# A change to a kernel

A Trainium2 kernel in raw Bass. Each change is traced through the code before it is run; then its result is given, and at the end why.

## The inputs

From the reference program:

~~~python
D_MODEL = 1024
BATCH = 1
SEQ = 1024
DEPTH = 1
GRID_W = 64
CTX_LEN = 256
N_HEADS = 8
N_KV_HEADS = 2
HEAD_DIM = 128
Q_PER_KV = N_HEADS // N_KV_HEADS
ATTN_WIDTH = N_HEADS * HEAD_DIM
KV_WIDTH = N_KV_HEADS * HEAD_DIM
WINDOW = 128
BLOCK = 128
ROPE_THETA = 10000.0
D_RNN = D_MODEL
N_LRU_BLOCKS = 16
LRU_BLOCK = D_RNN // N_LRU_BLOCKS
LRU_C = 8.0
LRU_CONV_W = 4
LRU_CONV_LEFT = 2
N_DIRS = 2
D_FF = 3 * D_MODEL
FFN_CONV_W = 3
N_MOD = 6
EPS = 1e-6
NEG_INF = -1e30
IN_SPLITS = (D_RNN, D_RNN, ATTN_WIDTH, KV_WIDTH, KV_WIDTH, D_MODEL, D_MODEL)
D_IN = sum(IN_SPLITS)
kernel_name = 'hybrid_rglru_swa_convffn_prefix_dit'
_drawn_inputs = setup_inputs
def setup_inputs(seed: int = 0) -> dict:
    key = jax.random.key(seed)
    ks = jax.random.split(key, 32)
    def nrm(k, shape, scale):
        return jax.random.normal(k, shape, jnp.float32) * scale
    u = jax.random.uniform(ks[14], (DEPTH, N_DIRS, D_RNN), jnp.float32, 0.9, 0.999)
    a0 = u ** (1.0 / LRU_C)
    return {
        'x': nrm(ks[0], (BATCH, SEQ, D_MODEL), 1.0),
        'c': nrm(ks[1], (BATCH, D_MODEL), 1.0),
        'ctx': nrm(ks[2], (BATCH, CTX_LEN, D_MODEL), 1.0),
        'c_ctx': nrm(ks[3], (D_MODEL,), 1.0),
        'w_mod': nrm(ks[4], (DEPTH, D_MODEL, N_MOD * D_MODEL), 0.5 * D_MODEL ** -0.5),
        'b_mod': nrm(ks[5], (DEPTH, N_MOD * D_MODEL), 0.02),
        'norm1_w': 1.0 + nrm(ks[6], (DEPTH, D_MODEL), 0.02),
        'w_in': nrm(ks[7], (DEPTH, D_MODEL, D_IN), D_MODEL ** -0.5),
        'lru_conv_w': nrm(ks[8], (DEPTH, LRU_CONV_W, D_RNN), LRU_CONV_W ** -0.5),
        'lru_conv_b': nrm(ks[9], (DEPTH, D_RNN), 0.02),
        'gate_a_w': nrm(ks[10], (DEPTH, N_DIRS, N_LRU_BLOCKS, LRU_BLOCK, LRU_BLOCK), LRU_BLOCK ** -0.5),
        'gate_a_b': nrm(ks[11], (DEPTH, N_DIRS, D_RNN), 0.02),
        'gate_x_w': nrm(ks[12], (DEPTH, N_DIRS, N_LRU_BLOCKS, LRU_BLOCK, LRU_BLOCK), LRU_BLOCK ** -0.5),
        'gate_x_b': nrm(ks[13], (DEPTH, N_DIRS, D_RNN), 0.02),
        'lru_lambda': jnp.log(a0) - jnp.log1p(-a0),
        'sink_logit': nrm(ks[15], (DEPTH, N_HEADS), 0.5),
        'w_o_rnn': nrm(ks[16], (DEPTH, D_RNN, D_MODEL), D_RNN ** -0.5),
        'w_o_attn': nrm(ks[17], (DEPTH, ATTN_WIDTH, D_MODEL), ATTN_WIDTH ** -0.5),
        'w_out': nrm(ks[18], (DEPTH, D_MODEL, D_MODEL), D_MODEL ** -0.5),
        'norm2_w': 1.0 + nrm(ks[19], (DEPTH, D_MODEL), 0.02),
        'w_up': nrm(ks[20], (DEPTH, D_MODEL, 2 * D_FF), D_MODEL ** -0.5),
        'ffn_conv_w': nrm(ks[21], (DEPTH, FFN_CONV_W, 2 * D_FF), FFN_CONV_W ** -0.5),
        'ffn_conv_b': nrm(ks[22], (DEPTH, 2 * D_FF), 0.02),
        'w_down': nrm(ks[23], (DEPTH, D_FF, D_MODEL), D_FF ** -0.5),
        'final_norm_w': 1.0 + nrm(ks[24], (D_MODEL,), 0.02),
    }
def setup_inputs(seed=0):
    import zlib
    import numpy as np
    out = dict(_drawn_inputs(seed))
    spreads = {}
    factors = {'ctx': 2.918,
     'norm1_w': 6.571,
     'gate_a_b': 21.744,
     'gate_x_b': 8.0,
     'sink_logit': 8.0,
     'norm2_w': 8.0,
     'ffn_conv_b': 8.0,
     'final_norm_w': 8.028}
    for name, (base, spread) in spreads.items():
        noise = np.random.default_rng([zlib.crc32(name.encode()), seed]).standard_normal(out[name].shape)
        drawn = base * np.exp(spread * noise) if base else spread * noise
        out[name] = __import__('jax').numpy.asarray(drawn.astype(out[name].dtype))
    for name, factor in factors.items():
        out[name] = (out[name] * factor).astype(out[name].dtype)
    return out
~~~

## The kernel

This version passes the check below. Parts that the changes do not touch are left out, as marked.

~~~python
import numpy as np
import concourse.bass as bass
from concourse import mybir
from contextlib import ExitStack
P = 128
D_MODEL, SEQ, CTX = 1024, 1024, 256
GRID_W, N_HEADS, HEAD_DIM, N_KV = 64, 8, 128, 2
Q_PER_KV = N_HEADS // N_KV
KV_WIDTH = N_KV * HEAD_DIM
D_FF = 3 * D_MODEL
LRU_C, N_MOD = 8.0, 6
EPS, NEG = 1e-6, -1e30
ROPE_THETA = 10000.0
KC = D_MODEL // P
XT = SEQ // P
TT = XT + CTX // P
ALL = CTX + SEQ
HALF = 512
FC = D_FF // P
KQ = KC // 2
NWP = FC - 2
PK = 6
PIECES = FC // PK
# ... lines 24 to 26 left out
COL_R, COL_RG, COL_Q = 0, D_MODEL, 2 * D_MODEL
# ... lines 28 to 30 left out
COL_GB = COL_GA + D_MODEL
C_LAM, C_N1, C_BMOD, C_LCW, C_LCB = 0, 16, 24, 72, 104
C_GAB, C_GXB, C_N2, C_FCB, C_C, C_CCTX = 112, 128, 144, 152, 200, 208
# ... lines 34 to 40 stand in the diff
    half = HEAD_DIM // 2
    inv = (np.float32(ROPE_THETA) ** (-np.arange(0, half, 2, dtype=np.float32) / np.float32(half))).astype(np.float32)
    row = np.repeat(np.arange(SEQ // GRID_W), GRID_W).astype(np.float32)
    col = np.tile(np.arange(GRID_W), SEQ // GRID_W).astype(np.float32)
    cos, sin = np.zeros((P, SEQ), np.float32), np.zeros((P, SEQ), np.float32)
    for axis, pos in enumerate((row, col)):
        ang = (pos[None, :] * inv[:, None]).astype(np.float32)
        for h in range(2):
            at = axis * half + h * (half // 2)
# ... lines 50 to 54 left out
    before = np.where(k >= q, 0.0, NEG).astype(np.float32)
    after = np.where(k <= q, 0.0, NEG).astype(np.float32)
    return np.stack([before, after], 1)
def build(nc, D, out):
    f32, f32r, bf16 = mybir.dt.float32, mybir.dt.float32r, mybir.dt.bfloat16
    ALU, ACT, AX = mybir.AluOpType, mybir.ActivationFunctionType, mybir.AxisListType
    ds = bass.ds
# ... lines 62 to 68 stand in the diff
    def sb(name, off, shape, dt=f32):
        at[name] = (off, off + (2 if dt == bf16 else 4) * int(np.prod(shape[1:])))
        assert at[name][1] <= 229368, name
        return nc.alloc_sbuf_tensor_at(name, shape, dt, offset=off)
# ... lines 73 to 81 left out
    pcol = const("pcol", [P, N_COL])
# ... lines 83 to 102 left out
    wst = [sb(f"wst{s}", RING + 4096 * s, [P, KC, P]) for s in range(2)]
    whi2 = sb("whi_both", RING + 8192, [P, 2, KC, P], f32r)
    wlo2 = sb("wlo_both", RING + 16384, [P, 2, KC, P], f32r)
    whi = [whi2[:, s, :, :] for s in range(2)]
    wlo = [wlo2[:, s, :, :] for s in range(2)]
    hx_hi = sb("hx_hi", HX, [P, KC, SEQ], f32r)
# ... lines 109 to 120 stand in the diff
    rstd_c = sb("rstd_c", B + 94208, [P, CTX])
# ... lines 122 to 124 left out
    junk = sb("junk", B + 111616, [P, D_MODEL])
    kf = [sb(f"kf{s}", (B + 90112, B)[s], [P, SEQ]) for s in range(N_KV)]
# ... lines 127 to 156 stand in the diff
    khi = sb("khi", B + 32768, [P, N_KV, ALL], f32r)
    klo = sb("klo", B + 43008, [P, N_KV, ALL], f32r)
    vf = sb("vf", B + 53248, [P, TT, KV_WIDTH])
# ... lines 160 to 222 left out
    with ctx:
        acc = [ctx.enter_context(nc.psum_tensor(f"acc{s}", [P, SEQ], f32)) for s in range(2)]
# ... lines 225 to 231 stand in the diff
        s_exp s_es s_rden n_act n_pool n_dve mask_b pt_full pt_hi_s pt_lo_s o_full o_read mg_hi mg_lo
        sqx_done ssx_done st_full st_root x1_half x1_part sq_last n2_a n2_hi n2_lo
        z_hi_s z_lo_s merged q_s v_s x1_head x1_last f_centre f_conv f_gelu passed_sp passed_pool dve_link kf_load ga_full ga_read""".split()
        S = {n: ctx.enter_context(nc.semaphore(n)) for n in names}
# ... lines 236 to 248 left out
        x_loaded = [ctx.enter_context(nc.semaphore(f"x_loaded{s}")) for s in range(KC)]
        wm_loaded = [ctx.enter_context(nc.semaphore(f"wm_loaded{s}")) for s in range(KC)]
        kw_loaded = [ctx.enter_context(nc.semaphore(f"kw_loaded{s}")) for s in range(N_KV)]
        w_loaded = [ctx.enter_context(nc.semaphore(f"w_loaded{s}")) for s in range(2)]
        acc_read = [ctx.enter_context(nc.semaphore(f"acc_read{s}")) for s in range(2)]
# ... lines 254 to 256 left out
        ga_stored = [ctx.enter_context(nc.semaphore(f"ga_stored{h}")) for h in range(2)]
# ... lines 258 to 265 stand in the diff
            if not isinstance(value, int) and (eng is nc.sync or eng is nc.gpsimd):
                eng.sem_inc(S["passed_sp" if eng is nc.sync else "passed_pool"], 1)
        def o_bank(t):
            return (acc[0][:, :], acc[1][:, :], gp[:, 0:SEQ], gp[:, SEQ:2 * SEQ])[t % 4]
        def full(eng, a0, per=0, i=0):
            wait(eng, S["acc_full"], a0 + 1 + per * i)
        def slot_read(eng, a0, per=0, i=0):
            wait(eng, acc_read[a0 % 2], a0 // 2 + 1 + per // 2 * i)
        def later(c, n):
            return not isinstance(c, int) or c >= n
        def pairs(eng, step):
# ... lines 277 to 279 left out
            with eng.Fori(2, KC // 2) as j:
# ... lines 281 to 293 stand in the diff
            step(1, 0, 2, (0, 1, 1))
# ... lines 295 to 315 left out
        def fac_source(e, f):
            gate, value = wup[e % 2]
# ... lines 318 to 336 left out
        def _(sp):
            sp.dma_start(silu[0][:, :], D["c"].to_broadcast([P, D_MODEL])).then_inc(S["c_loaded"], 16)
            sp.dma_start(silu[1][:, :], D["c_ctx"].rearrange("(o n) -> o n", o=1).to_broadcast([P, D_MODEL])).then_inc(S["c_loaded"], 16)
            sp.dma_start(pcol[:, :], D["columns"]).then_inc(S["par_loaded"], 16)
            sp.dma_start(sink[:, :], D["sink_logit"].to_broadcast([P, N_HEADS])).then_inc(S["par_loaded"], 16)
# ... lines 342 to 361 stand in the diff
                sp.dma_start(kraw[s][:, :, :], col(w_in, COL_K, s)).then_inc(kw_loaded[s], 16)
            for k in range(1, KC - 1):
                load_mod(k)
            sp.dma_start(craw[:, :, :], D["ctx_rows"]).then_inc(S["ctx_loaded"], 16)
            sp.wait_ge(S["kw_ready"], N_KV)
            load_mod(KC - 1)
            sp.dma_start(ident[:, :], D["ident"]).then_inc(S["late_loaded"], 16)
            sp.dma_start(masks[:, :, :], D["masks"]).then_inc(S["late_loaded"], 16)
            for n in range(2):
                load_w(col(w_in, COL_V, n), W_V + n)
            for n in range(2):
                load_w(col(w_in, COL_R, n), W_RC + n)
# ... lines 374 to 381 stand in the diff
                for b in range(2):
                    for q, name in ((0, "gate_a_w"), (2, "gate_x_w")):
                        src = D[name][0].rearrange("d n k m -> k n d m")
                        if isinstance(c, int):
                            blk = src[:, 2 * c + b, :, :]
                        else:
                            blk = src[:, ds(2 * c + b, 1), :, :].rearrange("k o d m -> k (o d) m")
# ... lines 389 to 402 stand in the diff
                slot_read(sp, A_S2 + s, 2, i)
                sp.dma_start(ra[s][:, :], ga_d.rearrange("k p n -> p k n")[:, ds(m, 1), :].rearrange("p o n -> p (o n)"))\
# ... lines 405 to 411 left out
            with sp.Fori(1, KC // 2) as i:
                for s in range(2):
                    load_w(col(w_or, P * s, 2 * i), W_S2 + 2 + s, per=2, i=i)
                    load_sg(2 * i + s, s, i)
# ... lines 416 to 421 stand in the diff
            sp.dma_start(kff[:, :, :], k_d.rearrange("h p n -> p h n")).then_inc(S["kf_load"], 16)
# ... lines 423 to 473 left out
            sp.wait_ge(S["w_ready"], W_S6 + 4)
# ... lines 475 to 478 left out
            def load_dn(n):
# ... lines 480 to 486 stand in the diff
            def up_step(e, i):
# ... lines 488 to 540 left out
        def _(pool):
            def ones_of(k):
                return ones[:, :].rearrange("p (o n) -> p o n", o=1).to_broadcast([P, k, P])
            def split_w(n0, kc=KC, last_use=None, per=0, i=0):
                s = n0 % 2
                wait(pool, w_loaded[s], 16 * (n0 // 2 + 1) + 16 * (per // 2) * i)
                if last_use is not None:
                    full(pool, last_use, per, i)
                nc.gpsimd.tensor_tensor(whi[s][:, 0:kc, :], wst[s][:, 0:kc, :], ones_of(kc), mult).then_inc(S["w_hi"], 1)
                pool.wait_ge(S["w_hi"], n0 + 1 + per * i)
                nc.gpsimd.tensor_tensor(wlo[s][:, 0:kc, :], wst[s][:, 0:kc, :], whi[s][:, 0:kc, :], sub)\
                    .then_inc(S["w_ready"], 1)
            nc.gpsimd.memset(ones[:, :], 1.0).then_inc(S["consts_set"], 1)
            nc.gpsimd.memset(epsc[:, :], EPS).then_inc(S["consts_set"], 1)
            def low_w(n):
                pool.wait_ge(S["w_hi"], n + 1)
                nc.gpsimd.tensor_tensor(wlo[n % 2][:, :, :], wst[n % 2][:, :, :], whi[n % 2][:, :, :], sub)\
                    .then_inc(S["w_ready"], 1)
            low_w(0)
            low_w(1)
            for s in range(N_KV):
                pool.wait_ge(S["kw_hi_s"], s + 1)
# ... lines 563 to 569 stand in the diff
                if not isinstance(c, int) or c > 0:
                    wait(pool, S["gate_full"], 4 * c)
                nc.gpsimd.tensor_tensor(ghi[:, :, :], gst[:, :, :], ones_of(4), mult).then_inc(S["g_hi_s"], 1)
                pool.wait_ge(S["g_hi_s"], c + 1)
                nc.gpsimd.tensor_tensor(glo[:, :, :], gst[:, :, :], ghi[:, :, :], sub).then_inc(S["g_ready"], 1)
            def gated_input(c, e):
                pool.wait_ge(S["gate_read"], 4 * c + 3)
                nc.gpsimd.tensor_tensor(si[0][:, :], si[0][:, :], xc[e][:, :], mult).then_inc(S["ix_done"], 1)
                pool.wait_ge(S["gate_read"], 4 * c + 4)
# ... lines 579 to 587 stand in the diff
            def chunk_step(i, e, j):
                if later(i, 2):
# ... lines 590 to 592 left out
                split_gates(i)
# ... lines 594 to 600 stand in the diff
            pool.wait_ge(S["w_ready"], W_S2 + 3)
            split_w(W_S2 + 3, last_use=A_S2 + 1)
# ... lines 603 to 668 left out
        def _(pe):
            mm = nc.tensor.matmul
            def three(out_ap, w_h, w_l, x_h, x_l, first, last):
                mm(out_ap, w_h, x_h, start=first, stop=False)
                mm(out_ap, w_h, x_l, start=False, stop=False)
                return mm(out_ap, w_l, x_h, start=False, stop=last)
            def weights(n0, per=0, i=0):
                pe.wait_ge(S["w_ready"], n0 + 1 + per * i)
            def slot_free(a0, per=0, i=0):
                slot_read(pe, a0 - 2, per, i)
            def half(a0, n0, h, x_h, x_l, kc=KC, width=HALF, paced=None):
                s = n0 % 2
                o = acc[a0 % 2][:, HALF * h:HALF * h + width]
                for k in range(kc):
                    if callable(paced):
                        paced(k)
                    elif paced is not None:
                        pe.wait_ge(S[paced], k + 1)
                    last = three(o, whi[s][:, k, :], wlo[s][:, k, :], x_h[:, k, HALF * h:HALF * h + width],
                                 x_l[:, k, HALF * h:HALF * h + width], k == 0, k == kc - 1)
                return last
# ... lines 690 to 747 left out
            last.then_inc(S["cx_full"], 1)
            pe.wait_ge(S["v_read"], 2)
            for kh in range(N_KV):
                o = gp[:, 2 * HALF + CTX * kh:2 * HALF + CTX * (kh + 1)]
# ... lines 752 to 769 stand in the diff
                    pe.wait_ge(S["xc_lo"], c + 1)
                if not (isinstance(c, int) and c == 0 and q == 0):
                    pe.wait_ge(S["gate_read"], 4 * c + q)
                for c0, c1 in ((0, 512), (512, 1024), (1024, ALL)):
                    x0 = c0 if q % 2 == 0 else (c0 + CTX) % ALL
                    x1 = x0 + c1 - c0
# ... lines 776 to 807 stand in the diff
                gate(KC - 1, 2 * j)
                weights(W_S2 + j)
# ... lines 810 to 812 left out
                half(A_S2 + j, W_S2 + j, 1, hx_hi, hx_lo).then_inc(S["acc_full"], 1)
            def branch_part(row, n0, k, h):
                part = slice(HALF * h, HALF * (h + 1))
# ... lines 816 to 1023 left out
        def _(act):
            def act_of(o, x, f, **kw):
                return nc.scalar.activation(o, x, f, **kw)
# ... lines 1027 to 1029 left out
            def high_w(n0, sem=None, value=0):
                act.wait_ge(w_loaded[n0 % 2], 16 * (n0 // 2 + 1))
                if sem is not None:
                    act.wait_ge(S[sem], value)
                act_of(whi[n0 % 2][:, :, :], wst[n0 % 2][:, :, :], ACT.Copy).then_inc(S["w_hi"], 1)
# ... lines 1035 to 1096 left out
            def lcw(t, c):
                return pcol[:, C_LCW + KC * t + c:C_LCW + KC * t + c + 1] if isinstance(c, int) else \
                    pcol[:, ds(c + (C_LCW + KC * t), 1)]
            def colat(tile, base, c):
                return tile[:, base + c:base + c + 1] if isinstance(c, int) else tile[:, ds(c + base, 1)]
# ... lines 1102 to 1108 left out
            act.wait_ge(S["v_read"], 4)
            act.dma_start(v_d[:, CTX // P:, :], vx[:, :, :]).then_inc(S["ksv_stored"], 16)
            act.wait_ge(S["cx_read"], 1)
            act.dma_start(v_d[:, 0:CTX // P, :], vctx[:, :, :]).then_inc(S["ksv_stored"], 16)
            act.wait_ge(S["cx_full"], 2)
# ... lines 1114 to 1146 stand in the diff
                d, is_r = q % 2, q < 2
# ... lines 1148 to 1150 left out
                dst, base = (sr[d], C_GAB) if is_r else (si[d], C_GXB)
# ... lines 1152 to 1171 left out
            def merge_gate_half(i, h):
                act.wait_ge(S["ga_full"], 2 * i - 3 + h)
                if later(i, 3):
                    act.wait_ge(ga_stored[h], 16 * (i - 2))
                act_of(sgh[h][:, :], gate_bank, ACT.Sigmoid).then_inc(S["ga_read"], 1)
                act.wait_ge(S["ga_read"], 2 * i - 3 + h)
                row = ga_d[i, :, HALF * h:HALF * (h + 1)] if isinstance(i, int) else \
                    ga_d.rearrange("k p n -> p k n")[:, ds(i, 1), HALF * h:HALF * (h + 1)].rearrange("p o n -> p (o n)")
                act.dma_start(row, sgh[h][:, :]).then_inc(ga_stored[h], 16)
# ... lines 1181 to 1216 left out
            act.wait_ge(S["w_ready"], W_S2 + 2)
            act_of(whi[W_S2 % 2][:, :, :], wst[W_S2 % 2][:, :, :], ACT.Copy).then_inc(S["w_hi"], 1)
            gate_sigmoid(KC - 1, 3)
            decays(KC - 1)
# ... lines 1221 to 1226 stand in the diff
            act.wait_ge(S["y_done"], 2 * KC)
# ... lines 1228 to 1351 left out
            for h in range(2):
# ... lines 1353 to 1356 left out
                part = slice(HALF * h, HALF * (h + 1))
                act_of(sqb[:, part], yq[:, KC - 1, part], ACT.Square).then_inc(S["sq_last"], 1)
            for h in range(2):
                part = slice(HALF * h, HALF * (h + 1))
# ... lines 1361 to 1366 left out
            for h in range(2):
                for k in range(KC):
                    act.wait_ge(S["n2_a"], KC * h + k + 1)
                    act_of(x_block[(k // KQ, h)][0][:, k % KQ, :], yq[:, k, HALF * h:HALF * (h + 1)], ACT.Identity,
                           bias=rest[:, 1, k:k + 1]).then_inc(S["n2_hi"], 1)
            def block_high(blk, src, sums):
                act.wait_ge(S["t_sum"], AT["t_sum"] + sums)
                act_of(blk[0][:, :, :], src, ACT.Copy).then_inc(S["t_hi"], 1)
            def plain_high(c):
                n0 = W_S6 + 2 + c
                act.wait_ge(w_loaded[c], 16 * (n0 // 2 + 1))
                act.wait_ge(S["plain_full"], AT["plain_full"] + c + 1)
                act_of(whi[c][:, :, :], wst[c][:, :, :], ACT.Copy).then_inc(S["w_hi"], 1)
            plain_high(0)
            plain_high(1)
            block_high(T2, t2f[:, :, :], 2 * KQ)
            block_high(T1, t1f[:, :, :], KQ)
            block_high(T3, t3f[:, :, :], 4 * KQ)
            def centre_of(p, src):
                act_of(ca[:, :], src, ACT.Identity, scale=conv_col(1, 0, p), bias=ffn_col(C_FCB, p)).then_inc(S["f_centre"], 1)
# ... lines 1387 to 1495 left out
        def _(dve):
            v = nc.vector
            links = [0]
            def link(ins):
                links[0] += 1
                ins.then_inc(S["dve_link"], 1)
                dve.wait_ge(S["dve_link"], links[0])
            def colat(tile, base, c):
                return tile[:, base + c:base + c + 1] if isinstance(c, int) else tile[:, ds(c + base, 1)]
# ... lines 1505 to 1526 left out
            def silu_row(e):
                dve.wait_ge(S["c_sig"], e + 1)
                v.tensor_tensor(silu[e][:, :], silu[e][:, :], sgm[e][:, :], mult).then_inc(S["silu_ready"], 1)
# ... lines 1530 to 1540 stand in the diff
                dve.wait_ge(S["mod_sum"], n + 2)
                bias = pcol[:, C_BMOD:C_BMOD + 2 * KC].rearrange("p (j k) -> p j k", j=2)
                v.tensor_tensor(mod[:, e, :, k:k + 1], msum[:, e, :, k:k + 1], bias[:, :, k:k + 1], add).then_inc(S["mod_add"], 1)
# ... lines 1544 to 1556 left out
                v.tensor_tensor(xsq[:, 2 * j + 1, :], xsq[:, 2 * j + 1, :], xsq[:, 2 * j, :], add).then_inc(S["sq_pair"], 1)
# ... lines 1558 to 1582 left out
                v.tensor_tensor(wlo[n % 2][:, :, :], wst[n % 2][:, :, :], whi[n % 2][:, :, :], sub).then_inc(S["w_ready"], 1)
# ... lines 1584 to 1590 left out
            def low_context(half):
                part = slice(KQ * half, KQ * (half + 1))
# ... lines 1593 to 1599 left out
            def taps(dst, src, n, w_at, last_sem, lk):
                for j, sh in ((0, -2), (1, -1), (3, 1)):
                    a, b = max(0, -sh), n - max(0, sh)
                    ins = v.scalar_tensor_tensor(out=dst(a, b), in0=src[:, a + sh:b + sh], scalar=w_at(j),
                                                 in1=dst(a, b), op0=mult, op1=add)
                    if j == 3:
                        ins.then_inc(last_sem, 1)
                    else:
                        lk(ins, j)
            def rotate_key(kh):
# ... lines 1610 to 1614 left out
                dve.wait_ge(k_swap[kh], 64)
# ... lines 1616 to 1638 stand in the diff
            def radicands(c):
# ... lines 1640 to 1644 left out
            def recur(c):
# ... lines 1646 to 1654 left out
                v.tensor_tensor(aa[0][:, CTX:], aa[0][:, CTX:], aa[1][:, 0:SEQ], add).then_inc(S["y_done"], 1)
# ... lines 1656 to 1673 stand in the diff
            recur(KC - 2)
            def low_row(c):
                dve.wait_ge(S["y_hi_s"], c + 1)
                v.tensor_tensor(r_lo[c][:, :], Y[:, c, :], r_hi[c][:, :], sub).then_inc(S["y_lo_s"], 1)
# ... lines 1678 to 1681 left out
            v.tensor_tensor(wlo[W_S2 % 2][:, :, :], wst[W_S2 % 2][:, :, :], whi[W_S2 % 2][:, :, :], sub).then_inc(S["w_ready"], 1)
# ... lines 1683 to 1780 left out
            def merge(m, s, i=0):
                slot_read(dve, A_S4 + 2 * s, 4, i)
                full(dve, A_S4 + 2 * s + 1, 4, i)
                v.tensor_tensor(sg[s][:, :], acc[0][:, :], sg[s][:, :], mult).then_inc(acc_read[0], 1)
                slot_read(dve, A_S4 + 2 * s + 1, 4, i)
# ... lines 1786 to 1792 stand in the diff
# ... lines 1793 to 1799 left out
            def rest_bias(a0, a1):
                bias = pcol[:, C_BMOD + 2 * KC:C_BMOD + 6 * KC].rearrange("p (a k) -> p a k", a=4)
# ... lines 1802 to 1804 left out
                v.tensor_tensor(crow[e][:, :], crow[e][:, :], csig[e][:, :], mult).then_inc(S["row_silu"], 1)
# ... lines 1806 to 1861 left out
            for h in range(2):
                part = slice(HALF * h, HALF * (h + 1))
# ... lines 1864 to 1880 left out
            for k in range(KQ):
                v.tensor_tensor(t1f[:, k, :], yq[:, k, HALF:SEQ], yq[:, k, 0:HALF], sub).then_inc(S["t_sum"], 1)
            def plain_low(c):
                dve.wait_ge(S["w_hi"], W_S6 + 2 + c + 1)
                v.tensor_tensor(wlo[c][:, :, :], wst[c][:, :, :], whi[c][:, :, :], sub).then_inc(S["w_ready"], 1)
            plain_low(0)
            for k in range(KQ):
                dve.wait_ge(S["t_sum"], AT["t_sum"] + k + 1)
                v.scalar_tensor_tensor(out=t2f[:, k, :], in0=yq[:, k + KQ, HALF:SEQ], scalar=rest[:, 1, k + KQ:k + KQ + 1],
                                       in1=t1f[:, k, :], op0=add, op1=sub).then_inc(S["t_sum"], 1)
# ... lines 1891 to 2052 left out
def columns(a):
    cols = np.zeros((P, N_COL), np.float32)
    for at_col, name in ((C_LAM, "lru_lambda"), (C_N1, "norm1_w"), (C_BMOD, "b_mod"), (C_LCW, "lru_conv_w"), (C_LCB, "lru_conv_b"),
                         (C_GAB, "gate_a_b"), (C_GXB, "gate_x_b"), (C_N2, "norm2_w"), (C_FCB, "ffn_conv_b"), (C_FCW, "ffn_conv_w")):
        part = np.asarray(a[name], np.float32).reshape(-1, P).T
        cols[:, at_col:at_col + part.shape[1]] = part
    return cols
def layouts(a):
    w_mod = np.asarray(a["w_mod"])[0].T.reshape(N_MOD, KC, P, D_MODEL)
    return {
        "x_rows": np.ascontiguousarray(np.asarray(a["x"])[0].T.reshape(KC, P, SEQ)),
        "ctx_rows": np.ascontiguousarray(np.asarray(a["ctx"])[0].T.reshape(KC, P, CTX).transpose(1, 0, 2)),
        "mod_first": np.ascontiguousarray(w_mod[0:2].transpose(1, 2, 0, 3)),
# ... lines 2066 to 2077 stand in the diff
    out = nc.dram_tensor("out_x", (1, SEQ, D_MODEL), mybir.dt.float32, kind="ExternalOutput").ap()
# ... lines 2079 to 2081 left out
~~~

## The check

Each version is built for the chip and then run in the instruction-level simulator with its race detector on. The run must end, and the outputs must be finite and agree with the reference within bounds. A version can fail by a data race, a semaphore race, a deadlock, NaN or inf, wrong values, a read of memory that it has not written, or a refusal by the build. The simulator fills memory that was never written with NaN and refuses most reads of bytes that still belong to an earlier tile.

## Change 1, to the kernel above

~~~diff
--- before.py
+++ after.py
@@ -34,7 +34,7 @@
 C_FCW = 224
 N_COL = C_FCW + 3 * 2 * FC
 W_V, W_RC = 2, 4
-W_S1, W_S2, W_Q, W_S4, W_S5, W_S6 = 10, 32, 42, 50, 66, 74
+W_S1, W_S2, W_Q, W_S4, W_S5, W_S6 = 5, 25, 35, 43, 59, 67
 A_S1, A_S2, A_Q, A_S4, A_S5 = 1, 17, 27, 35, 51
 A_ST2 = 59
 def rope_tables():
@@ -62,7 +62,7 @@
     mult, add, sub = ALU.mult, ALU.add, ALU.subtract
     SCALE = float(HEAD_DIM) ** -0.5
     CONST = 16512
-    RING = CONST + 6144
+    RING = CONST + 5888
     HX = RING + 6 * 4096
     B = HX + 65536
     at = {}
@@ -109,12 +109,13 @@
     hx_lo = sb("hx_lo", HX + 32768, [P, KC, SEQ], f32r)
     xraw = sb("xraw", HX + 32768, [P, KC, SEQ])
     xsq = sb("xsq", HX, [P, KC, SEQ])
-    wmod_at = [B, B + 8192, B + 16384, B + 24576, B + 49152, B + 57344, B + 65536, B + 73728]
-    wmod = [sb(f"wmod{k}", wmod_at[k], [P, 2, D_MODEL]) for k in range(KC)]
-    craw = sb("craw", B + 40960, [P, KC, CTX])
-    csq = sb("csq", B + 32768, [P, KC, CTX])
-    hc_hi = sb("hc_hi", B + 32768, [P, KC, CTX], f32r)
-    hc_lo = sb("hc_lo", B + 40960, [P, KC, CTX], f32r)
+    wmod_at = [(o, o + 4096) for o in (B, B + 8192, B + 16384, B + 24576, B + 49152, B + 57344, B + 65536, B + 73728)]
+    wmod_at[3] = (B + 24576, B + 45056)
+    wmod = [[sb(f"wmod{k}_{j}", wmod_at[k][j], [P, D_MODEL]) for j in range(2)] for k in range(KC)]
+    craw = sb("craw", B + 28672, [P, KC, CTX])
+    csq = sb("csq", B + 36864, [P, KC, CTX])
+    hc_lo = sb("hc_lo", B + 28672, [P, KC, CTX], f32r)
+    hc_hi = sb("hc_hi", B + 36864, [P, KC, CTX], f32r)
     silu = [sb(f"silu{e}", B + 81920 + 4096 * e, [P, D_MODEL]) for e in range(2)]
     sgm = [sb(f"sgm{e}", B + 95232 + 4096 * e, [P, D_MODEL]) for e in range(2)]
     rstd_x = sb("rstd_x", B + 90112, [P, SEQ])
@@ -127,30 +128,28 @@
     ks = [sb(f"ks{s}", (B + 4096, B + 24576)[s], [P, SEQ]) for s in range(N_KV)]
     kout = [sb(f"kout{s}", B + 49152 + 8192 * s, [P, ALL]) for s in range(N_KV)]
     vx = sb("vx", B + 8192, [P, XT, KV_WIDTH])
-    vctx = sb("vctx", B + 28672, [P, CTX // P, KV_WIDTH])
+    vctx = sb("vctx", B + 65536, [P, CTX // P, KV_WIDTH])
     cosA = sb("cosA", B + 16384, [P, SEQ])
     sinA = sb("sinA", B + 20480, [P, SEQ])
-    xc_ctx = sb("xc_ctx", B + 108352, [P, KC, CTX])
     Y = sb("Y", B, [P, KC, SEQ])
-    s1 = B + 32768
-    sr = [sb(f"sr{d}", s1 + 5120 * d, [P, ALL]) for d in range(2)]
-    si = [sb(f"si{d}", s1 + 10240 + 5120 * d, [P, ALL]) for d in range(2)]
-    aa = [sb(f"aa{d}", s1 + 20480 + 5120 * d, [P, ALL]) for d in range(2)]
-    qq = [sb(f"qq{d}", s1 + 30720 + 5120 * d, [P, ALL]) for d in range(2)]
-    gst = sb("gst", s1 + 40960, [P, 4, P])
-    ghi = sb("ghi", s1 + 43008, [P, 4, P], f32r)
-    glo = sb("glo", s1 + 45056, [P, 4, P], f32r)
-    xc = [sb("xc0", s1 + 47104, [P, ALL]), sb("xc1", s1 + 62464, [P, ALL])]
-    xch = sb("xch", s1 + 52224, [P, ALL], f32r)
-    xcl = sb("xcl", s1 + 57344, [P, ALL], f32r)
-    sgh = [sb(f"sgh{h}", s1 + 67584 + 2048 * h, [P, HALF]) for h in range(2)]
+    sr = [sb(f"sr{d}", B + 104448 + 5120 * d, [P, ALL]) for d in range(2)]
+    si = [sb(f"si{d}", B + 45056 + 5120 * d, [P, ALL]) for d in range(2)]
+    aa = [sb(f"aa{d}", B + 55296 + 5120 * d, [P, ALL]) for d in range(2)]
+    qq = [sb(f"qq{d}", B + 65536 + 5120 * d, [P, ALL]) for d in range(2)]
+    ghi = sb("ghi", B + 75776, [P, 4, P], f32r)
+    glo = sb("glo", B + 77824, [P, 4, P], f32r)
+    xc = [sb("xc0", B + 79872, [P, ALL]), sb("xc1", B + 95232, [P, ALL])]
+    xch = sb("xch", B + 84992, [P, ALL], f32r)
+    xcl = sb("xcl", B + 90112, [P, ALL], f32r)
+    sgh = [sb(f"sgh{h}", B + 100352 + 2048 * h, [P, HALF]) for h in range(2)]
+    gst = sb("gst", B + 114688, [P, 4, P])
     y_hi = sb("y_hi", B + 32768, [P, KC, SEQ], f32r)
     y_lo = sb("y_lo", B + 65536, [P, KC, SEQ], f32r)
-    r_at = [B + 106496, B + 110592, s1 + 47104, s1 + 67584, s1 + 52224, s1 + 57344, s1 + 40960, s1 + 20480]
+    r_at = [B + 32768, B + 36864, B + 79872, B + 100352, B + 84992, B + 90112, B + 40960, B + 55296]
     r_hi = [sb(f"r_hi{k}", r_at[k], [P, SEQ], f32r) for k in range(KC)]
     r_lo = [sb(f"r_lo{k}", B + 4096 * k, [P, SEQ], f32r) for k in range(KC)]
-    ra = [sb(f"ra{s}", s1 + 4096 * s, [P, SEQ]) for s in range(2)]
-    rt = [sb(f"rt{s}", s1 + 10240 + 4096 * s, [P, SEQ]) for s in range(2)]
+    ra = [sb(f"ra{s}", (B + 75776, B + 95232)[s], [P, SEQ]) for s in range(2)]
+    rt = [sb(f"rt{s}", B + 45056 + 4096 * s, [P, SEQ]) for s in range(2)]
     sg = [sb(f"sg{s}", B + 98304 + 4096 * s, [P, SEQ]) for s in range(2)]
     t1 = [sb(f"t1_{s}", B + 106496 + 4096 * s, [P, SEQ]) for s in range(2)]
     yq = sb("yq", B, [P, N_HEADS, SEQ])
@@ -225,7 +224,7 @@
         gp = ctx.enter_context(nc.psum_tensor("gp", [P, 4 * HALF], f32))
         names = """c_loaded par_loaded c_sig silu_ready lru_e lru_w consts_set sq_done x_root rstd_done xs_done
         mod_sum mod_add mod_ready hx_m_c hx_hi_c hx_lo_c hx_hi_x hx_lo_x kw_hi_s kw_ready k_full k_read c_sum c_root
-        v_full v_read cx_full cx_read rc_full rc_read ctx_loaded late_loaded sq_pair row_loaded row_sig row_silu g1_loaded
+        v_full v_read cx_full cx_read rc_full rc_read ctx_loaded late_loaded sq_pair row_loaded row_sig row_silu passed_act
         acc_full k_rope ksv_stored ctx_centre rest_acc rest_ready
         w_hi w_ready g_loaded g_zero g_hi_s g_ready xc_centre xc_ready xc_hi xc_lo gate_full
         gate_read ix_done ex_done th_done sq2_done m_done root_done b_done scan_done y_done y_hi_s y_lo_s q_swap q_cos q_sin q_rope kv_loaded rope_loaded k_hi_s k_lo_s vc_s s_full s_max s_neg
@@ -258,8 +257,8 @@
         sg_loaded = [ctx.enter_context(nc.semaphore(f"sg_loaded{s}")) for s in range(2)]
         xr_loaded = [ctx.enter_context(nc.semaphore(f"xr_loaded{s}")) for s in range(2)]
         up_loaded, g_stored, dn_loaded, g_loaded_k = x_loaded[0:2], x_loaded[2:4], x_loaded[4:6], wm_loaded[0:PK]
-        UP_AT, GS_AT, DN_AT, G_AT = 16, 16, 16, 16
-        wr_loaded, WR_AT = (x_loaded[6], x_loaded[7], wm_loaded[6]), 16
+        UP_AT, GS_AT, DN_AT, G_AT = 16, 16, 16, 32
+        wr_loaded, WR_AT = (x_loaded[6], x_loaded[7], wm_loaded[6]), (16, 16, 32)
         out_stored = [ctx.enter_context(nc.semaphore(f"out_stored{s}")) for s in range(2)]
         def wait(eng, sem, value):
             eng.wait_ge(sem, value)
@@ -281,13 +280,12 @@
                 step(2 * j, 0, j)
                 step(2 * j + 1, 1, j)
         def w_chunk(e, part):
-            return W_S1 - 2 + 3 * e + part
+            return W_S1 - 4 + 3 * e + part
         gate_bank = gp[:, 3 * HALF:4 * HALF]
         first_out = (gp[:, 0:SEQ], gp[:, SEQ:2 * SEQ], acc[1][:, :], acc[0][:, :])
         def v_bank(j):
             return gp[:, HALF * ((j + 1) % 4):HALF * ((j + 1) % 4) + HALF]
-        def rc_bank(c):
-            return gp[:, HALF * (3 - 3 * (c % 2)):HALF * (3 - 3 * (c % 2)) + CTX]
+        rc_bank = gp[:, 3 * HALF:3 * HALF + CTX]
         def units(eng, step, finish):
             step(0, 0, 0, None)
             step(0, 1, 1, (0, 0, 0))
@@ -342,20 +340,19 @@
             for k in range(KC):
                 sp.dma_start(xraw[:, k, :], D["x_rows"][k]).then_inc(x_loaded[k], 16)
             def load_mod(k):
-                sp.dma_start(wmod[k][:, :, :], D["mod_first"][k]).then_inc(wm_loaded[k], 16)
+                for j in range(2):
+                    sp.dma_start(wmod[k][j][:, :], D["mod_first"][k, :, j, :]).then_inc(wm_loaded[k], 16)
             load_mod(0)
             def load_w(src, n0, kc=KC, per=0, i=0):
-                if n0 >= 2:
+                if per or n0 >= 2:
                     wait(sp, S["w_ready"], n0 - 1 + per * i)
                 sp.dma_start(wst[n0 % 2][:, 0:kc, :], src).then_inc(w_loaded[n0 % 2], 16)
-            w_in = D["w_in"][0].rearrange("(k p) n -> p k n", p=P)
-            w_or = D["w_o_rnn"][0].rearrange("(k p) n -> p k n", p=P)
-            w_oa = D["w_o_attn"][0].rearrange("(k p) n -> p k n", p=P)
-            w_out = D["w_out"][0].rearrange("(k p) n -> p k n", p=P)
-            w_up = D["w_up"][0].rearrange("(k p) n -> p k n", p=P)
-            w_dn = D["w_down"][0].rearrange("(k p) n -> p k n", p=P)
+            w_in, w_or, w_oa, w_out, w_up = (D[n] for n in ("w_in", "w_o_rnn", "w_o_attn", "w_out", "w_up"))
+            w_dn = D["w_down"]
             def col(w, base, i):
-                return w[:, :, ds(base + i * P, P)] if not isinstance(i, int) else w[:, :, base + i * P:base + i * P + P]
+                if isinstance(i, int):
+                    return w[base // P + i]
+                return w.rearrange("b p k n -> p b k n")[:, ds(i + base // P, 1), :, :].rearrange("p o k n -> p (o k) n")
             load_w(col(w_in, COL_R, 0), 0)
             load_w(col(w_in, COL_RG, 0), 1)
             for s in range(N_KV):
@@ -374,8 +371,6 @@
             sp.wait_ge(S["mod_sum"], 2 * KC + 6)
             sp.dma_start(cosA[:, :], D["rope_cos"]).then_inc(S["rope_loaded"], 16)
             sp.dma_start(sinA[:, :], D["rope_sin"]).then_inc(S["rope_loaded"], 16)
-            for n in range(2, KC):
-                load_w(col(w_in, COL_R, n), W_RC + n)
             def load_gates(c, waits):
                 if waits is not None:
                     wait(sp, S["g_ready"], waits)
@@ -389,14 +384,12 @@
                         sp.dma_start(gst[64 * b:64 * b + 64, q:q + 2, 64 * b:64 * b + 64], blk).then_inc(S["g_loaded"], 16)
             sp.wait_ge(S["g_zero"], 1)
             load_gates(0, None)
+            load_w(col(w_in, COL_RG, 1), W_S1 + 1)
             def chunk_step(i, e, j):
                 if later(i, 2):
                     load_w(col(w_in, COL_R, i), w_chunk(e, 0), per=6, i=j)
                     load_w(col(w_in, COL_GA, i), w_chunk(e, 1), per=6, i=j)
                     load_w(col(w_in, COL_RG, i), w_chunk(e, 2), per=6, i=j)
-                else:
-                    load_w(col(w_in, COL_R, i), W_S1 + 2)
-                    load_w(col(w_in, COL_RG, i), W_S1 + 3)
                 load_gates(i, i)
             pairs(sp, chunk_step)
             def load_sg(m, s, i):
@@ -416,6 +409,7 @@
             load_w(col(w_in, COL_Q, 0), W_Q)
             load_w(col(w_in, COL_Q, 1), W_Q + 1)
             full(sp, A_S2 + 9)
+            slot_read(sp, A_S2 + 8)
             sp.dma_start(cosQ[:, :], D["rope_cos"]).then_inc(S["rope_loaded"], 16)
             sp.dma_start(sinQ[:, :], D["rope_sin"]).then_inc(S["rope_loaded"], 16)
             sp.wait_ge(S["ksv_stored"], 16 * 4)
@@ -480,7 +474,7 @@
                 if n >= 2:
                     sp.wait_ge(S["dn_ready"], AT["dn_ready"] + n - 1)
                 q, m = divmod(n, KC)
-                sp.dma_start(wst[n % 2][:, 0:PK, :], w_dn[:, PK * q:PK * (q + 1), P * m:P * (m + 1)]).then_inc(dn_loaded[n % 2], 16)
+                sp.dma_start(wst[n % 2][:, 0:PK, :], w_dn[q, m]).then_inc(dn_loaded[n % 2], 16)
             def load_row(j):
                 q, k = divmod(j, PK)
                 sp.dma_start(g_in[q % 2][k][:, :], g_d[j]).then_inc(g_loaded_k[k], 16)
@@ -563,7 +557,7 @@
                 nc.gpsimd.tensor_tensor(kw_lo[s][:, :, :], kraw[s][:, :, :], kw_hi[s][:, :, :], sub).then_inc(S["kw_ready"], 1)
             pool.wait_ge(S["mod_sum"], 4 * KC)
             nc.gpsimd.memset(gst[:, :, :], 0.0).then_inc(S["g_zero"], 1)
-            for n in range(W_RC, W_S1 + 2):
+            for n in range(W_RC, W_S1 + 1):
                 low_w(n)
             def split_gates(c):
                 wait(pool, S["g_loaded"], 64 * c + 64)
@@ -579,9 +573,8 @@
                 nc.gpsimd.tensor_tensor(si[1][:, 0:SEQ], si[1][:, 0:SEQ], xc[e][:, CTX:], mult).then_inc(S["ix_done"], 1)
                 nc.gpsimd.tensor_tensor(si[1][:, SEQ:], si[1][:, SEQ:], xc[e][:, 0:CTX], mult).then_inc(S["ix_done"], 1)
             split_gates(0)
-            for n in range(2):
-                pool.wait_ge(S["rc_full"], KC - 1 + n)
-                split_w(W_S1 + 2 + n)
+            pool.wait_ge(S["rc_full"], 1)
+            split_w(W_S1 + 1)
             def split_after(sem, value, n0, j):
                 wait(pool, S[sem], value)
                 split_w(n0, per=6, i=j)
@@ -594,7 +587,7 @@
                 if later(i, 2):
                     split_after("ga_full", 2 * i - 2, w_chunk(e, 3), j)
                 else:
-                    split_w(W_S1 + 4, last_use=A_S1 + 2)
+                    split_w(W_S1 + 2, last_use=A_S1 + 2)
             pairs(pool, chunk_step)
             split_w(W_S2 + 1, last_use=A_S1 + 15)
             gated_input(KC - 1, 1)
@@ -752,18 +745,14 @@
                 for k in range(KC):
                     last = three(o, kw_hi[kh][:, k, :], kw_lo[kh][:, k, :], hc_hi[:, k, :], hc_lo[:, k, :], k == 0, k == KC - 1)
             last.then_inc(S["cx_full"], 1)
-            for c in range(KC):
-                weights(W_RC + c)
-                if c < 2:
-                    pe.wait_ge(S["v_read"], 3 + c)
-                else:
-                    pe.wait_ge(S["rc_read"], c - 1)
-                n = (W_RC + c) % 2
+            def context_row(c, n):
                 for k in range(KC):
-                    last = three(rc_bank(c), whi[n][:, k, :], wlo[n][:, k, :], hc_hi[:, k, :], hc_lo[:, k, :], k == 0, k == KC - 1)
+                    last = three(rc_bank, whi[n % 2][:, k, :], wlo[n % 2][:, k, :], hc_hi[:, k, :], hc_lo[:, k, :], k == 0, k == KC - 1)
                 last.then_inc(S["rc_full"], 1)
+            weights(W_RC)
+            pe.wait_ge(S["v_read"], 4)
+            context_row(0, W_RC)
             pe.wait_ge(S["cx_read"], 2)
-            pe.wait_ge(S["rc_read"], KC)
             def gate(c, q):
                 if q == 0:
                     pe.wait_ge(S["g_ready"], c + 1)
@@ -776,32 +765,51 @@
                     last = three(gp[:, c0:c1], ghi[:, q, :], glo[:, q, :], xch[:, x0:x1], xcl[:, x0:x1], True, True)
                 last.then_inc(S["gate_full"], 1)
             def merge_gate_half(i, n0, h):
-                if later(i, 3) or h:
-                    pe.wait_ge(S["ga_read"], 2 * i - 4 + h)
+                if h:
+                    pe.wait_ge(S["ga_read"], 2 * i - 3)
                 for k in range(KC):
                     last = three(gate_bank, whi[n0 % 2][:, k, :], wlo[n0 % 2][:, k, :], hx_hi[:, k, HALF * h:HALF * (h + 1)],
                                  hx_lo[:, k, HALF * h:HALF * (h + 1)], k == 0, k == KC - 1)
                 last.then_inc(S["ga_full"], 1)
+            def first_step():
+                weights(W_S1)
+                slot_free(A_S1 + 2)
+                half(A_S1 + 2, W_S1, 0, hx_hi, hx_lo)
+                gate(0, 0)
+                pe.wait_ge(S["rc_read"], 1)
+                context_row(1, W_S1)
+                gate(0, 1)
+                half(A_S1 + 2, W_S1, 1, hx_hi, hx_lo).then_inc(S["acc_full"], 1)
+                gate(0, 2)
+                weights(W_S1 + 1)
+                slot_free(A_S1 + 3)
+                half(A_S1 + 3, W_S1 + 1, 0, hx_hi, hx_lo)
+                gate(0, 3)
+                half(A_S1 + 3, W_S1 + 1, 1, hx_hi, hx_lo).then_inc(S["acc_full"], 1)
             def chunk_step(i, e, j):
-                n_r, n_ga, n_rg = (w_chunk(e, q) for q in range(3)) if later(i, 2) else (W_S1 + 2, None, W_S1 + 3)
-                per = 6 if later(i, 2) else 0
+                if not later(i, 2):
+                    first_step()
+                    return
+                n_r, n_ga, n_rg = (w_chunk(e, q) for q in range(3))
                 gate(i - 1, 0)
-                weights(n_r, per, j)
+                weights(n_r, 6, j)
                 slot_free(A_S1, 2, i)
                 half(A_S1, n_r, 0, hx_hi, hx_lo)
                 gate(i - 1, 1)
+                pe.wait_ge(S["rc_read"], i)
+                if later(i, 3):
+                    pe.wait_ge(S["ga_read"], 2 * i - 4)
+                context_row(i, n_r)
                 half(A_S1, n_r, 1, hx_hi, hx_lo).then_inc(S["acc_full"], 1)
                 gate(i - 1, 2)
-                if n_ga is not None:
-                    weights(n_ga, per, j)
-                    merge_gate_half(i, n_ga, 0)
-                    gate(i - 1, 3)
-                    merge_gate_half(i, n_ga, 1)
-                weights(n_rg, per, j)
+                weights(n_ga, 6, j)
+                pe.wait_ge(S["rc_read"], i + 1)
+                merge_gate_half(i, n_ga, 0)
+                gate(i - 1, 3)
+                merge_gate_half(i, n_ga, 1)
+                weights(n_rg, 6, j)
                 slot_free(A_S1 + 1, 2, i)
                 half(A_S1 + 1, n_rg, 0, hx_hi, hx_lo)
-                if n_ga is None:
-                    gate(i - 1, 3)
                 half(A_S1 + 1, n_rg, 1, hx_hi, hx_lo).then_inc(S["acc_full"], 1)
             pairs(pe, chunk_step)
             for j in range(2):
@@ -1114,33 +1122,21 @@
             for kh in range(N_KV):
                 ins = act_of(kout[kh][:, 0:CTX], gp[:, 2 * HALF + CTX * kh:2 * HALF + CTX * (kh + 1)], ACT.Copy)
             ins.then_inc(S["cx_read"], 1)
-            def context_centre(c):
+            def context_centre(c, e):
                 act.wait_ge(S["rc_full"], c + 1)
-                act_of(xc_ctx[:, c, :], rc_bank(c), ACT.Identity, scale=lcw(2, c),
-                       bias=pcol[:, C_LCB + c:C_LCB + c + 1]).then_inc(S["ctx_centre"], 1)
-            context_centre(0)
-            high_w(W_RC + 2, "rc_full", 1)
-            act.wait_ge(S["rc_read"], 1)
-            act_of(xc[0][:, 0:CTX], xc_ctx[:, 0, :], ACT.Copy).then_inc(S["xc_centre"], 1)
-            for c in range(1, KC):
-                context_centre(c)
-                if c + 2 < KC:
-                    high_w(W_RC + c + 2, "rc_full", c + 1)
+                act_of(xc[e][:, 0:CTX], rc_bank, ACT.Identity, scale=lcw(2, c), bias=colat(pcol, C_LCB, c)).then_inc(S["ctx_centre"], 1)
+            context_centre(0, 0)
             act.wait_ge(S["cx_read"], 2)
             for kh in range(N_KV):
                 act.wait_ge(S["k_rope"], 3 * kh + 3)
                 act.dma_start(k_d[kh], kout[kh][:, :]).then_inc(S["ksv_stored"], 16)
-            act.wait_ge(S["rc_read"], KC)
             def centre(c, e):
                 if later(c, 2):
                     act.wait_ge(S["ix_done"], 3 * c - 3)
                     act.wait_ge(S["xc_lo"], c - 1)
-                if isinstance(c, int):
-                    src = xc_ctx[:, c, :]
-                else:
-                    src = xc_ctx[:, ds(c, 1), :].rearrange("p o n -> p (o n)")
-                act_of(xc[e][:, 0:CTX], src, ACT.Copy).then_inc(S["xc_centre"], 1)
+                context_centre(c, e)
                 full(act, A_S1, 2, c)
+                act.sem_inc(S["passed_act"], 1)
                 act_of(xc[e][:, CTX:], acc[1][:, :], ACT.Identity, scale=lcw(2, c), bias=colat(pcol, C_LCB, c))\
                     .then_inc(S["xc_centre"], 1)
             def gate_sigmoid(c, q):
@@ -1221,6 +1217,8 @@
             roots(KC - 1)
             act.wait_ge(S["m_done"], 2 * KC)
             for m in range(2):
+                if m == 1:
+                    act.wait_ge(S["ix_done"], 3 * KC)
                 full(act, A_S2 + m)
                 e = (A_S2 + m) % 2
                 act_of(ra[m][:, :], acc[e][:, :], ACT.Sigmoid).then_inc(acc_read[e], 1)
@@ -1530,11 +1528,11 @@
             def modulation(k, e, between=None):
                 n = 2 * KC * e + 2 * k
                 if e == 0:
-                    dve.wait_ge(wm_loaded[k], 16)
+                    dve.wait_ge(wm_loaded[k], 32)
                 for j in range(2):
                     if n + j:
                         dve.wait_ge(S["mod_sum"], n + j)
-                    v.scalar_tensor_tensor(out=junk[:, :], in0=wmod[k][:, j, :], scalar=1.0, in1=silu[e][:, :], op0=mult, op1=mult,
+                    v.scalar_tensor_tensor(out=junk[:, :], in0=wmod[k][j][:, :], scalar=1.0, in1=silu[e][:, :], op0=mult, op1=mult,
                                            accum_out=msum[:, e, j, k:k + 1]).then_inc(S["mod_sum"], 1)
                     if j == 0 and between is not None:
                         low_x(between)
@@ -1616,23 +1614,24 @@
                 v.tensor_tensor(ks[kh][:, :], ks[kh][:, :], sinA[:, :], mult).then_inc(S["k_rope"], 1)
                 dve.wait_ge(S["k_rope"], 3 * kh + 2)
                 v.tensor_tensor(kx, kx, ks[kh][:, :], add).then_inc(S["k_rope"], 1)
-            def context_taps(c):
+            def in_order(at):
+                def then(ins, j):
+                    ins.then_inc(S["xc_ready"], 1)
+                    dve.wait_ge(S["xc_ready"], at + (1 if j == 0 else 2))
+                return then
+            def context_taps(c, e, at):
                 dve.wait_ge(S["ctx_centre"], c + 1)
-                taps(lambda a, b: xc_ctx[:, c, a:b], rc_bank(c), CTX,
-                     lambda j: pcol[:, C_LCW + KC * j + c:C_LCW + KC * j + c + 1], S["rc_read"], lambda ins, j: link(ins))
-            def convolve(c, e):
-                dve.wait_ge(S["xc_centre"], 2 * c + (1 if isinstance(c, int) and c == 0 else 2))
-                def in_order(ins, j):
-                    ins.then_inc(S["xc_ready"], 1)
-                    dve.wait_ge(S["xc_ready"], 2 * c + (1 if j == 0 else 2))
+                taps(lambda a, b: xc[e][:, a:b], rc_bank, CTX,
+                     lambda j: colat(pcol, C_LCW + KC * j, c), S["rc_read"], in_order(at))
+            def convolve(c, e, at):
+                dve.wait_ge(S["xc_centre"], c + 1)
                 taps(lambda a, b: xc[e][:, CTX + a:CTX + b], acc[1][:, :], SEQ,
-                     lambda j: colat(pcol, C_LCW + KC * j, c), acc_read[1], in_order)
+                     lambda j: colat(pcol, C_LCW + KC * j, c), acc_read[1], in_order(at))
             def split_conv(c, e):
                 slot_read(dve, A_S1, 2, c)
                 if not (isinstance(c, int) and c == 0):
                     dve.wait_ge(S["gate_full"], 4 * c)
-                else:
-                    dve.wait_ge(S["xc_centre"], 2)
+                dve.wait_ge(S["rc_read"], c + 1)
                 v.tensor_copy(xch[:, :], xc[e][:, :]).then_inc(S["xc_hi"], 1)
                 dve.wait_ge(S["xc_hi"], c + 1)
                 v.tensor_tensor(xcl[:, :], xc[e][:, :], xch[:, :], sub).then_inc(S["xc_lo"], 1)
@@ -1656,18 +1655,16 @@
                 dve.wait_ge(S["y_done"], 2 * c + 1)
                 slot_read(dve, A_S1 + 1, 2, c)
                 v.tensor_tensor(chunk(Y, c), aa[0][:, CTX:], chunk(Y, c), mult).then_inc(S["y_done"], 1)
-            convolve(0, 0)
+            convolve(0, 0, 0)
             rotate_key(0)
             rotate_key(1)
-            context_taps(0)
-            context_taps(1)
+            context_taps(0, 0, 2)
             split_conv(0, 0)
-            for c in range(2, KC):
-                context_taps(c)
             def chunk_step(i, e, j):
                 if later(i, 2):
                     recur(i - 2)
-                convolve(i, e)
+                context_taps(i, e, 4 * i)
+                convolve(i, e, 4 * i + 2)
                 split_conv(i, e)
                 radicands(i - 1)
             pairs(dve, chunk_step)
@@ -1786,7 +1783,7 @@
                 dve.wait_ge(t1_loaded[s], 16 * i + 16)
                 v.tensor_tensor(chunk(yq, m), sg[s][:, :], t1[s][:, :], add).then_inc(S["merged"], 1)
             def add_rest(j, row, src, e, count):
-                dve.wait_ge(wr_loaded[e], WR_AT + count)
+                dve.wait_ge(wr_loaded[e], WR_AT[e] + count)
                 if j:
                     dve.wait_ge(S["rest_acc"], j)
                 v.scalar_tensor_tensor(out=src, in0=src, scalar=1.0, in1=row, op0=mult, op1=mult,
@@ -2066,12 +2063,19 @@
         "mod_rest": np.ascontiguousarray(w_mod[2:].reshape(RG, NG, P, D_MODEL).transpose(0, 2, 1, 3)),
         "columns": columns(a),
     }
+def by_column_block(w):
+    w = np.asarray(w)[0]
+    return np.ascontiguousarray(w.reshape(KC, P, -1, P).transpose(2, 1, 0, 3))
+def by_piece(w):
+    return np.ascontiguousarray(np.asarray(w)[0].reshape(PIECES, PK, P, KC, P).transpose(0, 3, 2, 1, 4))
 def kernel(**inputs):
     import concourse.bacc as bacc
     from concourse.bass_utils import run_bass_kernel_spmd
     nc = bacc.Bacc("TRN2", target_bir_lowering=False, num_devices=1)
     arrays = {name: np.ascontiguousarray(inputs[name]) for name in _INS}
     arrays.update(layouts(inputs))
+    arrays.update({n: by_column_block(inputs[n]) for n in ("w_in", "w_o_rnn", "w_o_attn", "w_out", "w_up")})
+    arrays["w_down"] = by_piece(inputs["w_down"])
     cos, sin = rope_tables()
     arrays.update(ident=np.eye(P, dtype=np.float32), masks=window_masks(), rope_cos=cos, rope_sin=sin)
     dram = {n: nc.dram_tensor(f"in_{n}", a.shape, mybir.dt.from_np(a.dtype), kind="ExternalInput").ap() for n, a in arrays.items()}
~~~

### Trace

1. Hunks in order.
 - `W_*` are renumbered: W_S1 10→5, W_S2 32→25, W_Q 42→35, W_S4 50→43, W_S5 66→59, W_S6 74→67. The `A_*` values stay.
 - RING moves down 256 bytes.
 - `wmod` splits into two tiles per k; `craw`, `csq`, `hc_*` move.
 - `vctx` moves to B+65536 and `xc_ctx` goes. The `sr` to `gst`, `r_at`, `ra`, `rt` tiles are re-placed.
 - `passed_act` replaces `g1_loaded`; G_AT and WR_AT rise.
 - `w_chunk` gets a new base; `rc_bank` becomes PSUM bank 3 of `gp` only.
 - SP: two DMAs per `load_mod`, blocked weight layouts, load order, one more wait before `cosQ`.
 - Pool: fewer `low_w`, one early `split_w`.
 - PE: `context_row` moves into the chunks through `first_step`.
 - ACT: `context_centre` writes `xc[e]`; there is an `ix_done` wait before `ra[1]`.
 - DVE: `wm_loaded` waits for 32, `in_order(at)`, taps per chunk.
 - Host: `by_column_block`, `by_piece`.

2. Space. RING = 16512+5888 = 22400 and B = 22400+24576+65536 = 112512. The highest changed tile is `gst`, ending at B+116736 = 229248, under 229368. `junk` ends at B+115712 and overlaps `gst`; the memset of `gst` follows `pool.wait_ge(S["mod_sum"], 4 * KC)`, the last use of `junk`. The constants below RING are partly left out.

3. Context operands now live through the chunks. `hc_lo` covers B+28672..36864, and Y's chunk 7 is B+28672..32768. Can Y chunk 7 be written while `context_row(7)` still reads `hc_lo`? Y's gate row comes from accumulator A_S1+1+14, which PE fills after `context_row(7, n_r)` in program order. The Trainium skill's TensorE page says matmuls complete in program order, so that accumulator's `acc_full` covers the row. `si[0]` starts at B+45056, exactly where `hc_hi` ends.

4. Bank 3 is shared by `rc_bank` and `gate_bank`; `gate` reaches only column 1280, which is bank 2. Trip i=2: `pe.wait_ge(S["rc_read"], 2)` covers row 1, then `context_row(2)`, then `rc_read` 3 before `merge_gate_half(2, ., 0)`. Trip i=3 adds `ga_read` 2, both halves of i=2. Trip 7 waits `rc_read` 7, `ga_read` 10, then `rc_read` 8. ACT reads the bank before `ctx_centre`, DVE after it, and `rc_read` comes from the last tap. The bank is ordered.

5. `xc_ready`. Each tap run increments it twice. `convolve(0,0,0)` waits 1, 2; `context_taps(0,0,2)` waits 3, 4; i=1 waits 5, 6 and 7, 8; i=7 waits 29 to 32. `xc_centre` is one per chunk, matching `c + 1`. `split_conv` gains `rc_read` c+1, which covers the final context tap.

6. Is there a cycle in the first chunk? PE issues `gate(0, 0)`, needing `xc_lo` 1. DVE reaches that after `context_taps(0,0,2)`, fed by `context_row(0, 4)` before `first_step`. `context_row(1, 5)` needs `rc_read` 1, which is already past. No cycle shows.

7. Weight numbering, early part. Loads 0..3 as before, 4 and 5 are COL_R 0 and 1, 6 is COL_RG 1. Chunk 2 (e=0, j=1): `w_chunk(0,0)` = 1, plus 6 = 7, so 7, 8, 9. Chunk 3: 4+6 = 10..12. Chunk 7: 4+18 = 22..24. W_S2 = 25 follows without a gap. Load 7 waits `w_ready` 6, so split 5 is done with slot 1. `split_w(6)` waits `w_loaded[0]` 64 (0, 2, 4, 6) and `rc_full` 1. `split_w(7)` waits `acc_full` 4, the last use of weight 5. These agree.

8. Every later base moved by 7, an odd number, so each later weight changes its ring slot. Code using `n0 % 2` follows: `act_of(whi[W_S2 % 2]...)` and the DVE counterpart do. Does any printed code name a slot by a literal? Yes, and no hunk touches it:
 `n0 = W_S6 + 2 + c`
 `act.wait_ge(w_loaded[c], 16 * (n0 // 2 + 1))`
 `act_of(whi[c][:, :, :], wst[c][:, :, :], ACT.Copy)`
and `plain_low(c)` reads `wst[c]`, `whi[c]`.

9. Old values: W_S6 = 74, c=0 gives n0 = 76, slot 0, threshold 16·39; loads 0, 2, .., 76 number 39. c=1 gives 77, slot 1, 16·39, and 1, 3, .., 77 number 39. Exact.

10. New values: W_S6 = 67. c=0 gives n0 = 69, whose slot under `load_w` is 1, but the wait is on `w_loaded[0]` for 16·35 = 560. Even loads 0..68 number 35, so it can pass on weight 68, and `wst[0]` then holds weight 68 or 70 instead of 69. c=1 gives n0 = 70 and waits `w_loaded[1]` for 16·36 = 576. Odd loads up to 70 are 1, 3, .., 69, which number 35, giving 560. The wait lacks 16.

11. Could the left-out loader save it by placing these loads in slot c itself? Its lines are not shown. With 67 and 68 placed by parity, slot 1 has 34 odd loads up to 67, plus one, 35. With all four placed by literals, slot 1 has 33 plus two, again 35. Of 71 loads, no such placement gives slot 1 the 36 it needs.

12. Could a later load supply the last 16? SP has `sp.wait_ge(S["w_ready"], W_S6 + 4)`, which is 71, before the later phase, and the printed `load_dn` raises `dn_loaded`, not `w_loaded`. `w_ready` 71 needs both `plain_low` calls; `plain_low(1)` waits `w_hi` 71, which `plain_high(1)` must give. ACT waits on SP and SP on ACT through DVE. That is a closed cycle.

13. Remaining places. `wm_loaded` gets 32 from two DMAs; the wait of 32 demands both. G_AT = 32 and WR_AT[2] = 32 carry the doubled base where those semaphores are reused; WR_AT[0..1] stay 16. `by_column_block` yields [block, p, k, n], and `col(w_or, P*s, 2*i)` selects block 2i+s. `w_down[q, m]` is [P, PK, P], matching `wst[..][:, 0:PK, :]`. `vctx` shares bytes with `qq[0]`; the waits on `ksv_stored` before that write are left out.

14. Weighing. The layout, bank and chunk counts close. The literal slots do not: ACT's `plain_high(1)` asks for 36 loads on a slot that gets 35, on every schedule. The unmatched read of `wst[0]` by `plain_high(0)` could also be reported as a race with load 70 or give wrong values, but only if the hidden loader uses `load_w`, and only if the detector does not see the load as landed. The forecast is a hang in the final phase.

Verdict before the run: it deadlocks (chance of passing: 7 in 100).

### Result

The version failed with a data race.

~~~text
RaceCondition: Single-core race (core 0)
READ(wst0_73) without proper synchronization with prior op WRITE(wst0_73) that updates w_loaded0 to 576, but this READ only waited on w_loaded0 >= 560. The prior op is SDMA packets on HWDGE queue of SP (qSPDynamicHW) engines 0,1,2,3,4,5,6,7,8,9,10,11,12,13,14,15 (#172 on engine 0).
Prior Instruction I-717 :  SP DMACopy wait:S[w_ready]>=69 out=[dt.float32@wst0_73_set:[[1024, 128], [1, 1024]]] in=[dt.float32@in_w_up_set+3276800:[[1024, 128], [1, 1024]]] queue=qSPDynamicHW mode=Copy oob_is_err=True cce_op=AluOpType.bypass single_packet=False ant_dge_precooked=True  update:S[w_loaded0]+=16
Current Instruction I-8324 : ACT Activation wait:S[rc_full]>=9 out=[dt.float32r@whi_both_75_set:[[2048, 128], [1, 1024]]] in=[dt.float32@wst0_73_set:[[1024, 128], [1, 1024]], 0, 1, 0] func=ActivationFunctionType.Copy  update:S[w_hi]++1
~~~

## Trying a fix

Steps 8 to 10 found it: `plain_high(0)` waits for `w_loaded0` 560 and reads `wst0`, which load 70 (`w_ready` 69, count 576) is filling, while weight 69 lies in slot 1. The slots in `plain_high` and `plain_low` must follow `n0 % 2`.

~~~diff
--- before.py
+++ after.py
@@ -1373,7 +1373,7 @@
             def plain_high(c):
                 n0 = W_S6 + 2 + c
-                act.wait_ge(w_loaded[c], 16 * (n0 // 2 + 1))
+                act.wait_ge(w_loaded[n0 % 2], 16 * (n0 // 2 + 1))
                 act.wait_ge(S["plain_full"], AT["plain_full"] + c + 1)
-                act_of(whi[c][:, :, :], wst[c][:, :, :], ACT.Copy).then_inc(S["w_hi"], 1)
+                act_of(whi[n0 % 2][:, :, :], wst[n0 % 2][:, :, :], ACT.Copy).then_inc(S["w_hi"], 1)
             plain_high(0)
             plain_high(1)
@@ -1879,6 +1879,7 @@
                 v.tensor_tensor(t1f[:, k, :], yq[:, k, HALF:SEQ], yq[:, k, 0:HALF], sub).then_inc(S["t_sum"], 1)
             def plain_low(c):
-                dve.wait_ge(S["w_hi"], W_S6 + 2 + c + 1)
-                v.tensor_tensor(wlo[c][:, :, :], wst[c][:, :, :], whi[c][:, :, :], sub).then_inc(S["w_ready"], 1)
+                n0 = W_S6 + 2 + c
+                dve.wait_ge(S["w_hi"], n0 + 1)
+                v.tensor_tensor(wlo[n0 % 2][:, :, :], wst[n0 % 2][:, :, :], whi[n0 % 2][:, :, :], sub).then_inc(S["w_ready"], 1)
             plain_low(0)
             for k in range(KQ):
~~~

Weight 69 then waits for `w_loaded[1]` at 16·35, the count of odd loads 1 to 69, and weight 70 for `w_loaded[0]` at 16·36, the count of even loads 0 to 70. Both match exactly, and the low parts read the same slots. No space or count is added. The risk is a left-out consumer on PE that still names slots 0 and 1 literally; `half` follows the parity, so passing is more likely. Chance of passing: 74 in 100.

The patched version passed the check.

The pass confirms that parity slots cure the fault, with outputs within bounds; the patched version was not run on a chip. It bears out that the left-out PE consumer does not need literal slots, the risk the forecast named. The two hunks were not tested apart. The patch adds no wait and gives up neither an overlap nor a part of the change; the printed lines show no other place to mend.

## Why change 1 failed

The rule that decides: a read must be ordered after the write that fills its bytes with the value it needs, and the next write of those bytes must be ordered after the read. Here the read of `wst[0]` waits for 560, load 68's count, and load 70 is ordered neither before the read nor after it. Before the change `W_S6 + 2` was 76, so `c` equalled `n0 % 2` and the literals named the right slots.

A chip would be harmed too: by the Trainium skill's DMA page only the full completion count means the data landed, and the other slot's weight would be wrong even when landed.

The trace in hindsight. Step 10 found the cause and placed the read beside weight 70. Step 14 went wrong: it made the race depend on whether "the detector does not see the load as landed" and put the hang first.

The detector judges by the semaphore value waited for, not by whether the bytes happen to have arrived. The order was printed too: `plain_high(0)` stands before `plain_high(1)` on ACT, and the wait that cannot be met belongs to the second. `load_w`'s wait of `n0 - 1` lets SP issue load 70 with no reference to ACT's read.

The hang of step 12 was never reached. The message shows load 70 as the 36th on slot 0, which leaves slot 1 with 35, so the hang stood behind the race. The patched version removes both, since each wait now asks its own slot for the count that slot reaches.

To carry over. When a change shifts a running index by an odd amount over a two-slot ring, check every place that names the slot by a literal instead of `n0 % 2`, and follow the first such read in its engine's order before any later wait that cannot be met.
